# A change to a kernel

A Trainium2 kernel in raw Bass. Each change is traced through the code before it is run; then its result is given, and at the end why.

## The inputs

From the reference program:

~~~python
D_MODEL = 2048
BATCH = 1
SEQ = 256
DEPTH = 1
HEAD_DIM = 128
MIX_WIDTH = D_MODEL
A_WIDTH = MIX_WIDTH // 2
B_WIDTH = MIX_WIDTH - A_WIDTH
A_HEADS = A_WIDTH // HEAD_DIM
B_SUB_DIM = HEAD_DIM // 2
B_HEADS = B_WIDTH // (2 * B_SUB_DIM)
B_VDIM = 2 * B_SUB_DIM
IN_WIDTH = 3 * A_WIDTH + 3 * B_WIDTH
D_FF = 5632
ROPE_THETA = 500000.0
ROPE_FRACTION = 4
DILATED_PATTERNS = ((128, 1), (512, 4), (2048, 16))
Q_BLOCK = 128
EPS = 1e-6
kernel_name = "hybrid_dilated_diff_macaron_block"
_drawn_inputs = setup_inputs
def setup_inputs(seed: int = 0) -> dict:
    key = jax.random.key(seed)
    ks = jax.random.split(key, 20)
    f32 = jnp.float32
    def nrm(k, shape, scale):
        return jax.random.normal(k, shape, f32) * scale
    def gain(k, shape):
        return 1.0 + 0.02 * jax.random.normal(k, shape, f32)
    return {
        "x": jax.random.normal(ks[0], (BATCH, SEQ, D_MODEL), f32),
        "ffn1_norm": gain(ks[1], (DEPTH, D_MODEL)),
        "ffn1_w_in": nrm(ks[2], (DEPTH, D_MODEL, 2 * D_FF), D_MODEL ** -0.5),
        "ffn1_w_out": nrm(ks[3], (DEPTH, D_FF, D_MODEL), D_FF ** -0.5),
        "mix_norm": gain(ks[4], (DEPTH, D_MODEL)),
        "w_in": nrm(ks[5], (DEPTH, D_MODEL, IN_WIDTH), D_MODEL ** -0.5),
        "a_q_norm": gain(ks[6], (DEPTH, HEAD_DIM)),
        "a_k_norm": gain(ks[7], (DEPTH, HEAD_DIM)),
        "b_q_norm": gain(ks[8], (DEPTH, B_SUB_DIM)),
        "b_k_norm": gain(ks[9], (DEPTH, B_SUB_DIM)),
        "lambda_q1": nrm(ks[10], (DEPTH, B_SUB_DIM), 0.1),
        "lambda_k1": nrm(ks[11], (DEPTH, B_SUB_DIM), 0.1),
        "lambda_q2": nrm(ks[12], (DEPTH, B_SUB_DIM), 0.1),
        "lambda_k2": nrm(ks[13], (DEPTH, B_SUB_DIM), 0.1),
        "a_out_norm": gain(ks[14], (DEPTH, HEAD_DIM)),
        "b_out_norm": gain(ks[15], (DEPTH, B_VDIM)),
        "w_out": nrm(ks[16], (DEPTH, MIX_WIDTH, D_MODEL), MIX_WIDTH ** -0.5),
        "ffn2_norm": gain(ks[17], (DEPTH, D_MODEL)),
        "ffn2_w_in": nrm(ks[18], (DEPTH, D_MODEL, 2 * D_FF), D_MODEL ** -0.5),
        "ffn2_w_out": nrm(ks[19], (DEPTH, D_FF, D_MODEL), D_FF ** -0.5),
    }
def setup_inputs(seed=0):
    import zlib
    import numpy as np
    out = dict(_drawn_inputs(seed))
    spreads = {}
    factors = {'ffn1_norm': 4.724,
     'a_q_norm': 5.378,
     'a_k_norm': 5.477,
     'b_q_norm': 6.316,
     'b_k_norm': 5.483,
     'lambda_q1': 200.0,
     'a_out_norm': 99.676,
     'b_out_norm': 123.568,
     'ffn2_norm': 26.12,
     'lambda_q2': 59.568,
     'lambda_k2': 26.12}
    for name, (base, spread) in spreads.items():
        noise = np.random.default_rng([zlib.crc32(name.encode()), seed]).standard_normal(out[name].shape)
        drawn = base * np.exp(spread * noise) if base else spread * noise
        out[name] = __import__('jax').numpy.asarray(drawn.astype(out[name].dtype))
    for name, factor in factors.items():
        out[name] = (out[name] * factor).astype(out[name].dtype)
    return out
~~~

## The kernel

This version passes the check below. Parts that the changes do not touch are left out, as marked.

~~~python
from contextlib import ExitStack
import numpy as np
import concourse.bass as bass
from concourse import mybir
ALU = mybir.AluOpType
ACT = mybir.ActivationFunctionType
F32 = mybir.dt.float32
F32R = mybir.dt.float32r
I32 = mybir.dt.int32
AX_X = mybir.AxisListType.X
P = 128
SEQ = 256
# ... lines 13 to 17 left out
NC = 512
KT = 4
# ... lines 20 to 31 left out
UK = 2
PARTS_D = [KT] * (KD // KT)
UNITS_D = 2 * len(PARTS_D)
FFN_ITERS = FF // NC
# ... lines 36 to 38 left out
KS = 4
K_PLAIN = KD - 2 * KS
IN_LOOPS = FFN_ITERS - 1
IN_PAIRS = IN_LOOPS // 2
# ... lines 43 to 53 stand in the diff
B_HEADS = B_GROUPS * HEADS_C
SEG = 3 * len(PARTS_D)
S_BLOCKS = (2, 5, 8, 10)
# ... lines 57 to 62 left out
LONG_RAW = ((0, 0, 0), (0, 2, 0), (2, 0, 0), (TSLOT, 0, 1), (2, 2, 0), (1, 2, 0), (TSLOT, 0, 3), (1, 0, 2), (3, 0, 0),
            (3, 2, 0), (2, 0, 0), (0, 2, 4), (2, 2, 0), (3, 0, 0), (3, 2, 0))
SHORT_RAW = LONG_RAW[:X3] + ((3, 0, 0), (TSLOT, 0, 4), (3, 2, 0))
PERIODS = ((0, 0, (3, 4)), (0, 1, (6, 7)), (0, 2, (9, 10)), (1, 0, (0, 1)), (1, 1, (3,)), (1, 2, (4,)), (1, 3, (6,)))
N_LONG = 4
OUT_ENDS = OUT_FIRST + N_LONG * LONG + (len(PERIODS) - N_LONG) * SHORT
# ... lines 69 to 75 stand in the diff
    return OUT_FIRST + LONG * min(m, N_LONG) + SHORT * max(m - N_LONG, 0)
def out_source(v):
    if v < OUT_FIRST:
# ... lines 79 to 82 left out
    m = max(m for m in range(len(PERIODS)) if period_at(m) <= v)
    w = v - period_at(m)
    slot, k0, made = (LONG_RAW if m < N_LONG else SHORT_RAW)[w]
    late = m < N_LONG and w >= X5
    return slot, k0, 2 + m + (0 if slot < 2 else min(m, N_LONG) + late), made and 4 * m + made
PROJ_ORDER = [(c, j) for j in range(3) for c in (0, 1)] + [(2, 0), (2, 1), (2, 2), (0, 3), (1, 3), (2, 3)] + [(3, j) for j in range(4)]
PROJ_BANK = (0, 1, 2, 1)
LANDED = np.cumsum([[0] * RAW, [2 + IN_LOOPS] * RAW, OUT_LANDED, [GROUPS * SEG // RAW] * RAW, [len(PARTS_D)] * RAW,
                    [2 + IN_LOOPS] * RAW, OUT_LANDED], axis=0).tolist()
UNITS_IN = IN_FIRST + IN_LOOPS * IN_UNITS
UNIT = np.cumsum([0, UNITS_IN, OUT_UNITS, 2 * GROUPS * SEG, 8 * len(PARTS_D), UNITS_IN, OUT_UNITS]).tolist()
READS = np.cumsum([[0, 0, 0], [FFN_ITERS, 0, 0], [2, 2, 0], [6, 6, 0], [1, 2, 1], [FFN_ITERS, 0, 0], [2, 2, 0]], axis=0).tolist()
IN1, OUT1, QKV, PROJ, IN2, OUT2 = range(6)
# ... lines 96 to 118 left out
def hybrid_layer_kernel(nc, x, ffn1_norm, ffn1_w_in, ffn1_w_out, mix_norm, w_in, a_q_norm, a_k_norm, b_q_norm,
# ... lines 120 to 125 left out
    with ExitStack() as ctx:
        def sb(name, shape, dt=F32, stack=ctx):
            return stack.enter_context(nc.sbuf_tensor(name, shape, dt))
        def sem(name):
            return ctx.enter_context(nc.semaphore(name))
        cst = sb("cst", [P, P + N_ROPE])
        x_sb = sb("x_sb", [P, TT, D])
        rows = sb("rows", [P, 2, TT, NC])
# ... lines 134 to 153 left out
        with ExitStack() as sums:
            b_11 = sb("b_11", [P, KS, NC], F32, sums)
            s_hi = sb("s_hi", [P, 4, KS, P], F32R, sums)
            b_21 = sb("b_21", [P, KS, NC], F32, sums)
            b_22 = sb("b_22", [P, KS, NC], F32, sums)
            b_12 = sb("b_12", [P, KS, NC], F32, sums)
            t_1 = sb("t_1", [P, KS, NC], F32, sums)
            act_raw = sb("act_raw", [P, IN_LOOPS * KT, SEQ], F32, sums)
        s_raw = t_1[:, :, :].rearrange("p k (f s) -> p f k s", s=P)
# ... lines 163 to 193 left out
        acc = [ctx.enter_context(nc.psum_tensor(f"acc{i}", [P, TT, NC], F32)) for i in range(2)]
        turn = [ctx.enter_context(nc.psum_tensor(f"turn{i}", [P, TT * NC], F32)) for i in range(2)]
# ... lines 196 to 200 left out
        partial = [turn[1][:, i * NC:(i + 1) * NC] for i in range(2)]
        product = {1: partial[0], 5: partial[1], 6: turn[0][:, 0:NC], 7: turn[0][:, NC:2 * NC]}
        banks = acc + [turn[1][:, :].rearrange("p (t n) -> p t n", n=NC)]
        ident = cst[:, 0:P]
        at = P
        rope = []
        for half in (16, 8):
# ... lines 208 to 232 left out
        lo_ready = sem("lo_ready")
        units_used = sem("units_used")
# ... lines 235 to 244 left out
        act_hi_ready = sem("act_hi_ready")
        act_ready = sem("act_ready")
        s_raw_ready = sem("s_raw_ready")
# ... lines 248 to 253 stand in the diff
        u_added = sem("u_added")
        x_added = sem("x_added")
        up_ready = sem("up_ready")
# ... lines 257 to 288 left out
        def in_raw(piece):
            if piece < B11:
                return w_raw[:, piece, :, :]
            return {B11: b_11, B12: b_12, B21: b_21, B22: b_22, T1: t_1}[piece][:, :, :]
# ... lines 293 to 305 left out
        def _(sp):
            def load(src, col, k0, count, slot, freed=None):
                if freed is not None:
                    sp.wait_ge(lo_ready, freed)
# ... lines 310 to 317 left out
            def load_in(src, s_in, i, first=False, pieces=tuple(FREED)):
                base = UNIT[s_in] + IN_FIRST
                for piece in pieces:
                    if not first:
                        sp.wait_ge(lo_ready, i * IN_UNITS + (base + FREED[piece]))
                    elif piece < B11:
                        sp.wait_ge(lo_ready, UNIT[s_in] + 2 * (piece + len(PARTS_D) + 1))
                    elif s_in == IN2:
                        sp.wait_ge(units_used, UNIT[s_in])
                    up = piece in (U0, U1, B12, B22)
                    col = (0 if first else i * NC) + ((1 if first else 2) * NC + up * FF)
                    if piece in (B11, B12, B21, B22):
                        k0 = K_PLAIN + (KS if piece in (B21, B22) else 0)
                        sp.dma_start(in_raw(piece), src[:, k0:k0 + KS, bass.ds(col, NC)]
                                     ).then_inc(block_landed[piece - B11], 16)
                    else:
                        load(src, col, piece % 2 * KT, KT, piece)
            def ffn(w1, w2, s_in, s_out, gain):
                gate_up = tiled(w1)
                if s_in == IN2:
                    load_first(gate_up, s_in)
                    load_in(gate_up, s_in, 0, True)
                with sp.Fori(0, IN_LOOPS - 1) as i:
                    load_in(gate_up, s_in, i)
                down = tiled(w2)
                for slot in range(RAW):
                    load(down, slot // 2 * NC, slot % 2 * KT, KT, slot, UNIT[s_out] - IN_UNITS + FREED[slot])
                for m, (p, g, js) in enumerate(PERIODS[:N_LONG]):
# ... lines 346 to 353 left out
                if gain is not None:
                    sp.wait_ge(act_ready, ROUNDS)
                    sp.wait_ge(s_raw_ready, S_GROUPS)
                    sp.dma_start(gain_row[:, :], gain.to_broadcast([P, D])).then_inc(gain_landed, 16)
                a, b = 2 * NC, 3 * NC
                prev = UNIT[s_out] + period_at(N_LONG - 1)
                j, k = S_BLOCKS[PERIODS[N_LONG][1]] * KT, PERIODS[N_LONG][2][0] * KT
# ... lines 361 to 364 left out
                for m in range(N_LONG, len(PERIODS)):
                    at = UNIT[s_out] + period_at(m)
                    n = 0 if s_out == OUT1 else 1
# ... lines 368 to 374 stand in the diff
            gate_up1 = tiled(ffn1_w_in)
            half = NC // 2
            sp.dma_start(x_sb[:, :, 0:half], x_dram[:, :, 0:half]).then_inc(x_half_landed, 16)
            sp.dma_start(w_raw[:, 0, 0:UK, :], gate_up1[:, 0:UK, 0:NC]).then_inc(w_half_landed[0], 16)
            sp.dma_start(x_sb[:, :, half:NC], x_dram[:, :, half:NC]).then_inc(x_landed[0], 16)
            sp.dma_start(w_raw[:, 0, UK:KT, :], gate_up1[:, UK:KT, 0:NC]).then_inc(raw_landed[0], 16)
            for c in range(1, 4):
                cols = slice(c * NC, (c + 1) * NC)
                sp.dma_start(x_sb[:, :, cols], x_dram[:, :, cols]).then_inc(x_landed[c], 16)
                if c == 1:
                    sp.dma_start(w_raw[:, 1, 0:UK, :], gate_up1[:, KT:KT + UK, 0:NC]).then_inc(w_half_landed[1], 16)
                    sp.dma_start(w_raw[:, 1, UK:KT, :], gate_up1[:, KT + UK:2 * KT, 0:NC]).then_inc(raw_landed[1], 16)
                else:
                    load(gate_up1, 0, KT * c, KT, c)
            load_first(gate_up1, IN1, RAW, RAW + 2)
            load_in(gate_up1, IN1, 0, True, (B11, B12))
            load_first(gate_up1, IN1, RAW + 2, RAW + 3)
            load_in(gate_up1, IN1, 0, True, (B22, B21))
            load_first(gate_up1, IN1, RAW + 3)
            load_in(gate_up1, IN1, 0, True, (G0,))
            sp.dma_start(cst[:, P:P + N_ROPE], consts[:, P + TT * SEQ:N_CONST]).then_inc(const_landed, 16)
            for gain, dst in ((a_q_norm, g_aq), (a_k_norm, g_ak), (a_out_norm, g_ao), (b_out_norm, g_bo),
                              (b_q_norm, g_bq), (b_k_norm, g_bk)):
                sp.dma_start(dst, gain.to_broadcast([P, gain.shape[1]])).then_inc(const_landed, 16)
            for n, gain in enumerate((a_q_norm, a_k_norm)):
                sp.dma_start(gain_col[:, n:n + 1], gain.rearrange("o d -> d o")).then_inc(const_landed, 16)
            for n, gain in enumerate((b_q_norm, b_k_norm)):
                for c in range(2):
                    sp.dma_start(gain_col[SUB * c:SUB * (c + 1), TT + n:TT + n + 1],
                                 gain.rearrange("o d -> d o")).then_inc(const_landed, 16)
            for n, vec in enumerate((lambda_q1, lambda_k1, lambda_q2, lambda_k2)):
                sp.dma_start(lam_in[:, n, :], vec.to_broadcast([P, SUB])).then_inc(const_landed, 16)
            load_in(gate_up1, IN1, 0, True, (G1, U0, U1))
            ffn(ffn1_w_in, ffn1_w_out, IN1, OUT1, mix_norm)
            qkv_w = tiled(w_in)
            for g in range(GROUPS):
# ... lines 411 to 417 left out
                if g == 0:
                    sp.wait_ge(units_used, UNIT[QKV])
                    sp.dma_start(mask[:, :, :], consts[:, P:P + TT * SEQ]
                                 .rearrange("p (t s) -> p t s", t=TT)).then_inc(mask_landed, 16)
            sp.wait_ge(rows_ready, ROWS[R_MIX] - UNREADY)
            sp.dma_start(gain_row[:, :], ffn2_norm.to_broadcast([P, D])).then_inc(gain_landed, 16)
# ... lines 424 to 427 left out
            for c in range(3):
                wait_read(sp, OUT2, c)
                sp.dma_start(out_dram[:, :, c * NC:(c + 1) * NC],
                             x_sb[:, :, c * NC:(c + 1) * NC]).then_inc(stored, 16)
            for t in range(TT):
                sp.wait_ge(last_rows, t + 1)
                sp.dma_start(out_dram[:, t, 3 * NC:4 * NC], x_sb[:, t, 3 * NC:4 * NC]).then_inc(stored, 16)
            sp.wait_ge(stored, 80)
        @block.tensor
        def _(pe):
            def unit(u, k0, count, lhs, bank, first, last, halves=False):
                pe.wait_ge(lo_ready, u + 1)
# ... lines 440 to 450 left out
                mm.then_inc(units_used, 1)
# ... lines 452 to 484 left out
            def in_unit(s_in, u0, half, v, k0, bank, begun, stop):
                pe.wait_ge(lo_ready, u0 + v + 1)
# ... lines 487 to 494 left out
                mm.then_inc(units_used, 1)
            def form(s_in, u0, half, p, lhs, o, start, stop):
                for v in (p, p + 1):
                    pe.wait_ge(lo_ready, u0 + v + 1)
                    slot = (UNIT[s_in] + IN_FIRST + half * IN_UNITS + v) % RING
                    for kk in range(UK):
                        at = UK * (v - p) + kk
                        hi, lo = (a[:, at, :] for a in lhs)
                        nc.tensor.matmul(o, hi, w_hi[:, slot, kk, :], start=start and at == 0, stop=False)
                        nc.tensor.matmul(o, hi, w_lo[:, slot, kk, :], start=False, stop=False)
                        mm = nc.tensor.matmul(o, lo, w_hi[:, slot, kk, :], start=False, stop=stop and at == KS - 1)
                    mm.then_inc(units_used, 1)
            def block_of(half, t):
                k0 = K_PLAIN + half * KS
                return tuple(a[:, k0:k0 + KS, t * P:(t + 1) * P] for a in h)
# ... lines 510 to 518 left out
            def early_unit(v, split, count):
# ... lines 520 to 523 left out
                pe.wait_ge(lo_ready, v + 1)
                early_pass(v, w_lo, h_hi, range(UK)).then_inc(units_used, 1)
            def first_unit():
# ... lines 527 to 537 left out
                pe.wait_ge(lo_ready, 1)
                early_pass(0, w_lo, h_hi, range(1, UK)).then_inc(units_used, 1)
            def hidden_first(s_in, r0):
                u0 = UNIT[s_in]
                bank_wait(s_in, 0, 0)
                if s_in == IN1:
# ... lines 544 to 560 left out
            def hidden(s_in, i, half, r0, n):
                at = paired(i, half)
                u0 = at(IN_UNITS, UNIT[s_in] + IN_FIRST)
                bank_wait(s_in, 0, at(1, 1))
                for v in range(P1):
# ... lines 566 to 568 left out
                if s_in == IN2:
                    pe.wait_ge(bank_free[2], READS[s_in][2])
                form(s_in, u0, half, P1, block_of(0, 0), partial[0], True, True)
                form(s_in, u0, half, P5, sum_of(1), partial[1], True, True)
                in_unit(s_in, u0, half, UP0, 0, 1, False, False)
                form(s_in, u0, half, P2, block_of(1, 0), banks[0][:, 0, :], False, True)
                in_unit(s_in, u0, half, UP1, UK, 1, True, False)
# ... lines 576 to 584 stand in the diff
                pe.wait_ge(lo_ready, u + 1)
                slot = u % RING
                for kk in range(UK):
# ... lines 588 to 591 left out
                mm.then_inc(units_used, 1)
# ... lines 593 to 597 left out
            def period(s_out, n, m):
                p, g, js = PERIODS[m]
                u0 = UNIT[s_out] + period_at(m)
                j = S_BLOCKS[g]
                begin, end = g == 0, m in (N_LONG - 2, len(PERIODS) - 1)
# ... lines 603 to 608 left out
                if m == 0:
                    pe.wait_ge(partial_added, IN_LOOPS * (n + 1))
# ... lines 611 to 615 left out
                out_form(u0 + Q2, out_block(j, 1, 0), banks[0][:, 0, :], opens, False)
# ... lines 617 to 627 left out
                out_form(u0 + Q3, out_sum(g, 4), banks[1][:, 0, :], opens, False)
# ... lines 629 to 758 left out
            ffn(IN1, OUT1, ROWS[R_FFN1], 0, False)
# ... lines 760 to 779 left out
            ffn(IN2, OUT2, ROWS[R_FFN2], 1, True)
        @block.scalar
        def _(act):
            def split_hi(stage, first, last, parts):
                for v in range(first, last):
# ... lines 785 to 788 left out
                    if u >= RING:
                        act.wait_ge(units_used, u - RING + 1)
# ... lines 791 to 793 left out
            def split_in_hi(s_in, i, half, n, first, last):
                at = paired(i, half)
                for v in range(first, last):
# ... lines 797 to 803 stand in the diff
                        act.wait_ge(block_landed[piece - B11], at(16, (IN_LOOPS * n + 1) * 16))
                    act.wait_ge(units_used, at(IN_UNITS, UNIT[s_in] + IN_FIRST + v - RING + 1))
                    slot = (UNIT[s_in] + IN_FIRST + half * IN_UNITS + v) % RING
                    nc.scalar.activation(w_hi[:, slot, :, :], in_raw(piece)[:, k0:k0 + UK, :],
                                         ACT.Copy).then_inc(hi_ready, 1)
            def split_out_hi(s_out, n, first, last):
                for v in range(first, last):
# ... lines 811 to 817 stand in the diff
                    src = t_raw if slot == TSLOT else w_raw[:, slot, k0:k0 + UK, :]
                    nc.scalar.activation(w_hi[:, u % RING, :, :], src, ACT.Copy).then_inc(hi_ready, 1)
# ... lines 820 to 837 left out
            def copy_partial(s_in, at):
                act.wait_ge(units_used, at(IN_UNITS, UNIT[s_in] + IN_FIRST + P1 + 2))
                nc.scalar.activation(rows[:, 0, 0, :], partial[0], ACT.Copy).then_inc(partial_copied, 1)
# ... lines 841 to 843 left out
            def round_act(j):
                src = act_raw[:, KT * j:KT * (j + 1), :] if j < IN_LOOPS else act_last
# ... lines 846 to 849 left out
            def round_in_sums(n):
                act.wait_ge(s_raw_ready, S_GROUPS * n + 1)
                nc.scalar.activation(s_hi[:, :, :, :], s_raw, ACT.Copy).then_inc(s_hi_ready, 1)
            def round_sums(n, g):
                act.wait_ge(s_raw_ready, S_GROUPS * n + 2 + g)
                nc.scalar.activation(h_hi[:, 4 * g:4 * g + 4, :], s_out_rows, ACT.Copy).then_inc(s_hi_ready, 1)
            def copy_m1(s_out, n, p, m):
# ... lines 857 to 863 stand in the diff
                act.wait_ge(bank_free[0], at(1, READS[s_in][0] + 2))
                for t in range(TT):
                    s = nc.scalar.activation(rows[:, 0, t, :], rows[:, 0, t, :], ACT.Silu, scale=rstd[:, t:t + 1])
# ... lines 867 to 881 left out
            def ffn(s_in, s_out, r0, n, updated, final):
# ... lines 883 to 904 left out
                act.wait_ge(units_used, UNIT[s_in] + UNITS_D)
                for t in range(TT):
                    s = nc.scalar.activation(rows[:, 0, t, :], acc[0][:, t, :], ACT.Silu, scale=rstd[:, t:t + 1])
# ... lines 908 to 971 left out
            def copy_chunk(q):
                g, kind = divmod(q, 3)
                act.wait_ge(units_used, UNIT[QKV] + UNITS_D * (q + 1))
# ... lines 975 to 1077 left out
            ffn(IN1, OUT1, ROWS[R_FFN1], 0, lambda: act.wait_ge(x_landed[3], 16), False)
# ... lines 1079 to 1109 left out
            ffn(IN2, OUT2, ROWS[R_FFN2], 1, lambda: wait_read(act, PROJ, 3), True)
        @block.vector
        def _(dve):
            chain = [0]
            def link(ins):
                chain[0] += 1
                ins.then_inc(dve_chain, 1)
                dve.wait_ge(dve_chain, chain[0])
            def split_lo(stage, first, last, parts):
                for v in range(first, last):
# ... lines 1120 to 1123 left out
                    nc.vector.tensor_tensor(w_lo[:, slot, 0:count, :], w_raw[:, v // 2 % RAW, k0:k0 + count, :],
                                            w_hi[:, slot, 0:count, :].bitcast(F32),
                                            ALU.subtract).then_inc(lo_ready, 1)
            def split_in_lo(s_in, i, half, first, last):
                at = paired(i, half)
                for v in range(first, last):
                    piece, k0 = IN_RAW[v % IN_UNITS]
                    slot = (UNIT[s_in] + IN_FIRST + half * IN_UNITS + v) % RING
                    dve.wait_ge(hi_ready, at(IN_UNITS, UNIT[s_in] + IN_FIRST + v + 1))
                    nc.vector.tensor_tensor(w_lo[:, slot, :, :], in_raw(piece)[:, k0:k0 + UK, :],
                                            w_hi[:, slot, :, :].bitcast(F32), ALU.subtract).then_inc(lo_ready, 1)
            def split_out_lo(s_out, first, last):
                for v in range(first, last):
# ... lines 1137 to 1140 left out
                    nc.vector.tensor_tensor(w_lo[:, u % RING, :, :], src, w_hi[:, u % RING, :, :].bitcast(F32),
                                            ALU.subtract).then_inc(lo_ready, 1)
            def weight_sum(o, a, b, op):
                nc.vector.tensor_tensor(o, a, b, op).then_inc(sum_ready, 1)
            def turn_split_lo(r, dst_hi, dst_lo, k, pair):
                dve.wait_ge(turn_hi, r + 1)
                nc.vector.tensor_tensor(dst_lo[:, bass.ds(k, 4), :], turn4[pair],
                                        dst_hi[:, bass.ds(k, 4), :].bitcast(F32),
                                        ALU.subtract).then_inc(turn_split, 1)
# ... lines 1150 to 1158 left out
            def inverse_root(y, src, width, done=None, count=0):
                n = y.shape[1]
                mean, square, bits = root[:, 0:n], root[:, 16:16 + n], root[:, 32:32 + n].bitcast(I32)
                link(nc.vector.tensor_scalar(mean, src, 1.0 / width, EPS, ALU.mult, ALU.add))
                link(nc.vector.tensor_scalar(bits, mean.bitcast(I32), 1, None, ALU.arith_shift_right))
                link(nc.vector.tensor_scalar(y.bitcast(I32), bits, -1, ROOT_MAGIC, ALU.mult, ALU.add))
                for step in range(3):
                    link(nc.vector.tensor_tensor(square, y, y, ALU.mult))
                    link(nc.vector.scalar_tensor_tensor(square, square, -0.5, mean, ALU.mult, ALU.mult))
                    last = nc.vector.scalar_tensor_tensor(y, square, 1.5, y, ALU.add, ALU.mult)
                    if step < 2 or done is None:
                        link(last)
# ... lines 1171 to 1173 left out
            def norm_factor(n):
                dve.wait_ge(x_squared, 8 * (n + 1))
                link(nc.vector.tensor_reduce(rstd[:, :], sumsq[:, :, :], AX_X, ALU.add))
                inverse_root(rstd[:, :], rstd[:, :], D, rstd_ready, n + 1)
                if n != 1:
                    link(nc.vector.tensor_scalar(half_rstd[:, :], rstd[:, :], 0.5, None, ALU.mult))
            def gain_x(r, c, turned):
# ... lines 1181 to 1183 left out
                nc.vector.tensor_tensor(rows[:, xg_at[c], :, :], x_sb[:, :, cols],
                                        gain_row[:, cols].unsqueeze(1).to_broadcast([P, TT, NC]),
                                        ALU.mult).then_inc(rows_ready, 1)
            def add(o, psum, other):
                return nc.vector.tensor_tensor(o, psum, other, ALU.add)
            def round_act(n, j):
# ... lines 1190 to 1193 left out
                src = act_raw[:, k, :] if j < IN_LOOPS else act_last
                nc.vector.tensor_tensor(act_lo[:, k, :], src, act_hi[:, k, :].bitcast(F32),
                                        ALU.subtract).then_inc(act_ready, 1)
            def hidden(s_in, i, half, n, ending=False):
                at = paired(i, half)
                u0 = UNIT[s_in] + IN_FIRST
                sums, copies, done = SUMS * n, 3 * IN_LOOPS * n, IN_LOOPS * n + 1
# ... lines 1201 to 1232 stand in the diff
                if ending:
                    round_act(n, 1)
                split_in_lo(s_in, i, half, 24, 26)
                dve.wait_ge(units_used, at(IN_UNITS, u0 + IN_UNITS))
                add(rows[:, 1, :, :], acc[1][:, :, :], rows[:, 1, :, :]).then_inc(up_ready, 1)
                dve.wait_ge(up_ready, at(1, done))
                dve.wait_ge(gated, at(1, done))
                nc.vector.tensor_tensor(rows[:, 0, :, :], rows[:, 0, :, :], rows[:, 1, :, :],
                                        ALU.mult).then_inc(rows_ready, 1)
            def activation_wide(first, last):
                wide = rows[:, :, :, :].rearrange("p b t n -> p (b t n)").rearrange("p (k s) -> p k s", s=SEQ)
                to, k = slice(KS * first, KS * last), slice(K_PLAIN + KS * first, K_PLAIN + KS * last)
# ... lines 1245 to 1250 stand in the diff
                link(nc.vector.tensor_tensor(raw[:, 1], raw[:, 0], a_11, ALU.subtract))
                nc.vector.tensor_tensor(raw[:, 3], a_12, raw[:, 1], ALU.subtract).then_inc(s_raw_ready, 1)
            def out_sums(n, g):
# ... lines 1254 to 1258 left out
                src = act_raw[:, k0:k0 + KT, :] if S_BLOCKS[g] < IN_LOOPS else act_last
                activation_sums(s_out_raw, *(src[:, UK * half:UK * (half + 1), t * P:(t + 1) * P]
                                             for half in range(2) for t in range(TT)))
            def split_out_sums(n, g):
                dve.wait_ge(s_hi_ready, S_GROUPS * n + 2 + g)
                k = slice(4 * g, 4 * g + 4)
                nc.vector.tensor_tensor(h_lo[:, k, :], s_out_rows, h_hi[:, k, :].bitcast(F32),
                                        ALU.subtract).then_inc(s_ready, 1)
            def split_sums(n):
                dve.wait_ge(s_hi_ready, S_GROUPS * n + 1)
                nc.vector.tensor_tensor(s_lo[:, :, :, :], s_raw, s_hi[:, :, :, :].bitcast(F32),
                                        ALU.subtract).then_inc(s_ready, 1)
            def update_x(stage, c, units):
                dve.wait_ge(units_used, UNIT[stage] + units)
                bank = place(stage, c)[0]
                for t in range(TT):
                    o = x_sb[:, t, c * NC:(c + 1) * NC]
                    by = 1.0 if stage == PROJ else half_rstd[:, t:t + 1]
                    s = nc.vector.scalar_tensor_tensor(o, banks[bank][:, t, :], by, o, ALU.mult, ALU.add)
                s.then_inc(bank_free[bank], 1)
                wait_read(dve, stage, c)
            def ffn(s_in, s_out, r0, n, final):
                if n == 0:
# ... lines 1282 to 1285 left out
                    activation_wide(0, 1)
                    split_lo(s_in, 7, 8, PARTS_D)
# ... lines 1288 to 1294 stand in the diff
                    split_sums(n)
                    split_lo(s_in, 16, 20, PARTS_D)
                    lambda_sums()
                else:
                    split_lo(s_in, 4, 8, PARTS_D)
                    turn_split_lo(r0 - 1, h_hi, h_lo, 12, 0)
                    norm_factor(2 * n)
# ... lines 1302 to 1308 stand in the diff
                dve.wait_ge(bank_free[0], READS[s_in][0] + 1)
                dve.wait_ge(units_used, UNIT[s_in] + 2 * UNITS_D)
                nc.vector.tensor_tensor(rows[:, 0, :, :], acc[1][:, :, :], rows[:, 0, :, :], ALU.mult).then_inc(rows_ready, 1)
# ... lines 1312 to 1317 left out
            def last_update(stage, c):
                bank = place(stage, c)[0]
                for t in range(TT):
                    if t == 0:
                        dve.wait_ge(first_half, 1)
                    else:
                        dve.wait_ge(units_used, UNIT[stage] + OUT_UNITS)
                    o = x_sb[:, t, c * NC:(c + 1) * NC]
                    nc.vector.scalar_tensor_tensor(o, banks[bank][:, t, :], half_rstd[:, t:t + 1], o,
# ... lines 1327 to 1333 stand in the diff
                dve.wait_ge(raw_landed[1], 16 * (LANDED[s_out][1] + 2 + m))
                if m > N_LONG:
                    dve.wait_ge(lo_ready, at - SHORT + SHORT_Q4 + 1)
                weight_sum(t_raw, b_12, b_11, ALU.subtract)
# ... lines 1338 to 1343 left out
                dve.wait_ge(sum_ready, made + 1)
                weight_sum(b_12, b_22, b_12, ALU.subtract)
                dve.wait_ge(lo_ready, at + Q5 + 1)
                weight_sum(t_raw, b_22, t_raw, ALU.subtract)
                split_out_lo(s_out, u0 + Q3, u0 + X3)
                dve.wait_ge(sum_ready, made + 3)
            def long_period(s_out, n, m, x1, x5, x6, x7, x8):
                u0, at = period_at(m), UNIT[s_out] + period_at(m)
                b_21 = w_raw[:, 0, UK:KT, :]
                begin_products(s_out, n, m, x1)
                dve.wait_ge(lo_ready, at + Q2 + 1)
                weight_sum(b_21, b_21, t_raw, ALU.subtract)
# ... lines 1356 to 1364 left out
            def short_period(s_out, n, m):
                u0, at = period_at(m), UNIT[s_out] + period_at(m)
                begin_products(s_out, n, m, nothing)
                dve.wait_ge(lo_ready, at + Q6 + 1)
                weight_sum(t_raw, w_raw[:, 0, UK:KT, :], t_raw, ALU.subtract)
# ... lines 1370 to 1372 left out
            def down(s_out, r0, n, final):
                r = r0 + FFN_ITERS
                done = 8 * n
                def add_m6(p, m):
                    u0 = UNIT[s_out] + period_at(m)
                    dve.wait_ge(m1_copied, 2 * n + p + 1)
                    dve.wait_ge(units_used, u0 + Q6 + 1)
                    add(rows[:, p, 1, :], product[6], rows[:, p, 0, :]).then_inc(u_added, 1)
                    dve.wait_ge(u_added, done + 4 * p + 1)
                    if p:
                        dve.wait_ge(lo_ready, u0 + SHORT_Q4 + 1)
                    add(rows[:, 1 - p, 0, :], product[5], rows[:, p, 1, :]).then_inc(u_added, 1)
                def add_m7(p, m):
                    dve.wait_ge(units_used, UNIT[s_out] + period_at(m) + Q7 + 1)
                    add(rows[:, p, 1, :], product[7], rows[:, p, 1, :]).then_inc(u_added, 1)
                    dve.wait_ge(u_added, done + 4 * p + 2)
                    add(rows[:, 1 - p, 1, :], product[7], rows[:, 1 - p, 0, :]).then_inc(u_added, 1)
# ... lines 1390 to 1454 left out
            def lambda_sums():
# ... lines 1456 to 1458 left out
                nc.vector.tensor_reduce(lam[:, 0:2], lam_prod[:, :, :], AX_X, ALU.add).then_inc(lam_sums, 1)
# ... lines 1460 to 1464 left out
            def scale_qk(m):
# ... lines 1466 to 1470 left out
                nc.vector.tensor_reduce(ss.rearrange("p (t h) -> p t h", t=TT),
                                        squares[:, :, :].rearrange("p t (h d) -> p t h d", d=width),
                                        AX_X, ALU.add).then_inc(qk_summed, 1)
# ... lines 1474 to 1546 left out
            nc.vector.tensor_tensor(w_lo[:, 0, 0, :], w_raw[:, 0, 0, :], w_hi[:, 0, 0, :].bitcast(F32),
                                    ALU.subtract).then_inc(first_split, 1)
            dve.wait_ge(hi_ready, 1)
            nc.vector.tensor_tensor(w_lo[:, 0, 1, :], w_raw[:, 0, 1, :], w_hi[:, 0, 1, :].bitcast(F32),
                                    ALU.subtract).then_inc(lo_ready, 1)
# ... lines 1552 to 1559 left out
            split_lo(IN1, 4, 5, PARTS_D)
            scale_norm(2)
            ffn(IN1, OUT1, ROWS[R_FFN1], 0, False)
# ... lines 1563 to 1600 left out
            ffn(IN2, OUT2, ROWS[R_FFN2], 1, True)
        @block.gpsimd
        def _(pool):
            chain = [0]
            def link(ins):
# ... lines 1606 to 1611 stand in the diff
            pool.wait_ge(ident_ready, 1)
            pool.wait_ge(const_landed, 16 * 17)
            nc.gpsimd.memset(gain_col[0:HD // 4, 0:2], 1.0).then_inc(col_ready, 1)
# ... lines 1615 to 1620 stand in the diff
                for kind, gain in enumerate(norms):
                    g_1, g_2 = (gain[:, half * n:half * (n + 1)].unsqueeze(1).to_broadcast([P, TT, half]) for n in range(2))
                    for n, (f, g) in enumerate(((cos, g_1), (sin, g_2), (cos, g_2), (sin, g_1))):
                        s = nc.gpsimd.tensor_tensor(turns[:, kind, n, :, :], f, g, ALU.mult)
            link(s)
            for m in range(2 * GROUPS):
# ... lines 1627 to 1636 left out
                for n, v in enumerate((x1, x2, x2, x1)):
                    f = turns[:, kind, n, :, :].unsqueeze(2).to_broadcast([P, TT, heads, half])
                    s = nc.gpsimd.tensor_tensor(temps[n], v, f, ALU.mult)
# ... lines 1640 to 1645 stand in the diff
def kernel(**inputs):
    import concourse.bacc as bacc
    from concourse.bass_utils import run_bass_kernel_spmd
# ... lines 1649 to 1657 left out
~~~

## The check

Each version is built for the chip and then run in the instruction-level simulator with its race detector on. The run must end, and the outputs must be finite and agree with the reference within bounds. A version can fail by a data race, a semaphore race, a deadlock, NaN or inf, wrong values, a read of memory that it has not written, or a refusal by the build. The simulator fills memory that was never written with NaN and refuses most reads of bytes that still belong to an earlier tile.

## Change 1, to the kernel above

~~~diff
--- before.py
+++ after.py
@@ -43,11 +43,12 @@
 IN_FIRST = 16
 G0, G1, U0, U1, B11, B12, B21, B22, T1 = range(9)
 IN_RAW = ((G0, 0), (G0, 2), (G1, 0), (G1, 2), (B11, 0), (B11, 2), (T1, 0), (T1, 2), (U0, 0), (B21, 0), (B21, 2),
-          (U0, 2), (T1, 0), (T1, 2), (B22, 0), (B22, 2), (B21, 0), (B21, 2), (B12, 0), (B12, 2), (U1, 0), (U1, 2))
+          (U0, 2), (T1, 0), (T1, 2), (B22, 0), (B22, 2), (B12, 0), (B12, 2), (B21, 0), (B21, 2), (U1, 0), (U1, 2))
 IN_UNITS = len(IN_RAW)
-P1, P5, UP0, P2, UP1, P6, P3, P4, P7, UP2 = 4, 6, 8, 9, 11, 12, 14, 16, 18, 20
-SUM_OF = {P5: 1, P5 + 1: 1, P6: 3, P6 + 1: 3, P4: 4, P4 + 1: 4, P7: 2, P7 + 1: 2}
-FREED = {G0: 2, G1: 4, B11: 6, U0: 12, B22: 16, B21: 18, B12: 20, U1: 22}
+P1, P5, UP0, P2, UP1, P6, P3, P7, P4, UP2 = 4, 6, 8, 9, 11, 12, 14, 16, 18, 20
+SUM_OF = {P5: 1, P5 + 1: 1, P6: 3, P6 + 1: 3, P7: 2, P7 + 1: 2}
+IN_SUMS = 3
+FREED = {G0: 2, G1: 4, B11: 6, U0: 12, B22: 16, B12: 18, B21: 20, U1: 22}
 assert 2 * IN_UNITS % RING == 0 and K_PLAIN == 2 * KT and IN_LOOPS == 2 * IN_PAIRS and KS == KT
 B_GROUPS = 2
 HEADS = GROUPS * HEADS_C
@@ -69,7 +70,7 @@
 OUT_UNITS = OUT_ENDS + 8
 END_SLOTS = (2, 0, 1, 3)
 OUT_LANDED = [2 + len(PERIODS)] * 2 + [2 + len(PERIODS) + N_LONG] * 2
-SUMS = 4 * IN_LOOPS + 4 * len(PERIODS)
+SUMS = IN_SUMS * IN_LOOPS + 4 * len(PERIODS)
 ROUNDS = FFN_ITERS
 S_GROUPS = 1 + len(S_BLOCKS)
 def period_at(m):
@@ -248,6 +249,7 @@
         s_hi_ready = sem("s_hi_ready")
         s_ready = sem("s_ready")
         sum_ready = sem("sum_ready")
+        full_sum_landed = sem("full_sum_landed")
         partial_copied = sem("partial_copied")
         partial_added = sem("partial_added")
         m1_copied = sem("m1_copied")
@@ -368,7 +370,7 @@
                     ending = m == len(PERIODS) - 1
                     j, k = (ENDS[1] * KT, ENDS[0] * KT) if ending else (S_BLOCKS[PERIODS[m + 1][1]] * KT, PERIODS[m + 1][2][0] * KT)
                     load(down, a, k, KT, 2, at + X2 + 1)
-                    sp.wait_ge(sum_ready, SUMS * n + 4 * (IN_LOOPS + m + 1))
+                    sp.wait_ge(sum_ready, SUMS * n + IN_SUMS * IN_LOOPS + 4 * (m + 1))
                     load(down, a, j, KT, 0)
                     load(down, b, k if ending else j, KT, 1, at + Q7 + 1)
                     load(down, b, j if ending else k, KT, 3, at + SHORT_X4 + 1)
@@ -576,9 +578,9 @@
                 pe.wait_ge(partial_copied, at(3, 3 * IN_LOOPS * n + 1))
                 form(s_in, u0, half, P6, sum_of(2), partial[0], True, True)
                 form(s_in, u0, half, P3, sum_of(4), banks[1][:, 0, :], False, False)
-                form(s_in, u0, half, P4, block_of(1, 1), banks[0][:, 1, :], False, True)
                 pe.wait_ge(partial_copied, at(3, 3 * IN_LOOPS * n + 2))
                 form(s_in, u0, half, P7, sum_of(3), partial[0], True, True)
+                form(s_in, u0, half, P4, block_of(1, 1), banks[0][:, 1, :], False, True)
                 for v in range(UP2, IN_UNITS):
                     in_unit(s_in, u0, half, v, UK * (v - UP2 + 2), 1, True, v == IN_UNITS - 1)
             def out_form(u, lhs, o, start, stop):
@@ -797,7 +799,9 @@
                     later, w = divmod(v, IN_UNITS)
                     piece, k0 = IN_RAW[w]
                     if w in SUM_OF:
-                        act.wait_ge(sum_ready, at(4, SUMS * n + SUM_OF[w]))
+                        act.wait_ge(sum_ready, at(IN_SUMS, SUMS * n + SUM_OF[w] + IN_SUMS * later))
+                    elif w in (P4, P4 + 1):
+                        act.wait_ge(full_sum_landed, at(16, 16 * (IN_LOOPS * n + 1 + later)))
                     elif piece < B11:
                         act.wait_ge(raw_landed[piece], at(16, (LANDED[s_in][piece] + later + 3) * 16))
                     else:
@@ -811,7 +815,7 @@
                     u = UNIT[s_out] + v
                     slot, k0, landed, made = out_source(v)
                     if made:
-                        act.wait_ge(sum_ready, SUMS * n + 4 * IN_LOOPS + made)
+                        act.wait_ge(sum_ready, SUMS * n + IN_SUMS * IN_LOOPS + made)
                     else:
                         act.wait_ge(raw_landed[slot], (LANDED[s_out][slot] + landed) * 16)
                     act.wait_ge(units_used, u - RING + 1)
@@ -857,7 +861,7 @@
                 if p:
                     act.wait_ge(s_ready, S_GROUPS * (n + 1))
                 else:
-                    act.wait_ge(sum_ready, SUMS * n + 4 * (IN_LOOPS + m + 1))
+                    act.wait_ge(sum_ready, SUMS * n + IN_SUMS * IN_LOOPS + 4 * (m + 1))
                 act.wait_ge(units_used, UNIT[s_out] + period_at(m) + Q1 + 1)
                 nc.scalar.activation(rows[:, p, 0, :], product[1], ACT.Copy).then_inc(m1_copied, 1)
             def silu(s_in, at):
@@ -1201,32 +1205,29 @@
                 landed = at(16, (IN_LOOPS * n + 1) * 16)
                 dve.wait_ge(block_landed[B11 - B11], landed)
                 dve.wait_ge(block_landed[B12 - B11], landed)
-                weight_sum(t_1[:, :, :], b_12[:, :, :], b_11[:, :, :], ALU.subtract)
+                weight_sum(t_1[:, :, :], b_12[:, :, :], b_11[:, :, :], ALU.add)
                 split_in_lo(s_in, i, half, 4, 5)
                 dve.wait_ge(block_landed[B22 - B11], landed)
-                dve.wait_ge(sum_ready, at(4, sums + 1))
-                weight_sum(b_12[:, :, :], b_22[:, :, :], b_12[:, :, :], ALU.subtract)
+                dve.wait_ge(sum_ready, at(IN_SUMS, sums + 1))
+                weight_sum(b_12[:, :, :], b_22[:, :, :], b_12[:, :, :], ALU.add)
                 split_in_lo(s_in, i, half, 5, 9)
                 dve.wait_ge(lo_ready, at(IN_UNITS, u0 + P5 + 2))
-                weight_sum(t_1[:, :, :], b_22[:, :, :], t_1[:, :, :], ALU.subtract)
-                split_in_lo(s_in, i, half, 9, 14)
-                dve.wait_ge(sum_ready, at(4, sums + 3))
-                dve.wait_ge(lo_ready, at(IN_UNITS, u0 + P2 + 2))
-                weight_sum(b_21[:, :, :], b_21[:, :, :], t_1[:, :, :], ALU.subtract)
-                split_in_lo(s_in, i, half, 14, 18)
+                weight_sum(t_1[:, :, :], b_22[:, :, :], t_1[:, :, :], ALU.add)
+                split_in_lo(s_in, i, half, 9, 17)
                 dve.wait_ge(units_used, at(IN_UNITS, u0 + P6 + 2))
                 dve.wait_ge(partial_copied, at(3, copies + 1))
                 add(rows[:, 1, 0, :], partial[0], rows[:, 0, 0, :]).then_inc(partial_copied, 1)
-                split_in_lo(s_in, i, half, 18, 22)
+                split_in_lo(s_in, i, half, 17, 21)
                 dve.wait_ge(units_used, at(IN_UNITS, u0 + P7 + 2))
                 dve.wait_ge(partial_copied, at(3, copies + 2))
                 add(rows[:, 0, 1, :], partial[0], rows[:, 1, 0, :]).then_inc(partial_copied, 1)
-                add(rows[:, 1, 0, :], partial[1], rows[:, 1, 0, :])
+                nc.vector.tensor_tensor(rows[:, 1, 0, :], partial[1], rows[:, 1, 0, :], ALU.subtract)
                 dve.wait_ge(partial_copied, at(3, copies + 3))
-                add(rows[:, 1, 1, :], partial[1], rows[:, 0, 1, :]).then_inc(partial_added, 1)
+                nc.vector.tensor_tensor(rows[:, 1, 1, :], partial[1], rows[:, 0, 1, :],
+                                        ALU.subtract).then_inc(partial_added, 1)
                 if ending:
                     round_act(n, 0)
-                split_in_lo(s_in, i, half, 22, 23)
+                split_in_lo(s_in, i, half, 21, 23)
                 dve.wait_ge(partial_added, at(1, done))
                 add(rows[:, 0, :, :], acc[0][:, :, :], rows[:, 0, :, :]).then_inc(bank_free[0], 1)
                 split_in_lo(s_in, i, half, 23, 24)
@@ -1245,6 +1246,11 @@
                 link(nc.vector.tensor_tensor(wide[:, to, :], h_hi[:, k, :].bitcast(F32), h_lo[:, k, :].bitcast(F32),
                                              ALU.add))
                 return [wide[:, KS * half:KS * (half + 1), t * P:(t + 1) * P] for half in range(2) for t in range(TT)]
+            def signed_sums(raw, a_11, a_21, a_12, a_22):
+                link(nc.vector.tensor_tensor(raw[:, 0], a_21, a_22, ALU.subtract))
+                nc.vector.tensor_tensor(raw[:, 2], a_11, a_21, ALU.subtract)
+                link(nc.vector.tensor_tensor(raw[:, 1], raw[:, 0], a_11, ALU.subtract))
+                nc.vector.tensor_tensor(raw[:, 3], a_12, raw[:, 1], ALU.add).then_inc(s_raw_ready, 1)
             def activation_sums(raw, a_11, a_21, a_12, a_22):
                 link(nc.vector.tensor_tensor(raw[:, 0], a_22, a_21, ALU.add))
                 nc.vector.tensor_tensor(raw[:, 2], a_11, a_21, ALU.subtract)
@@ -1288,7 +1294,7 @@
                     dve.wait_ge(turn_split, 4)
                     blocks = activation_wide(1, 2)
                     split_lo(s_in, 8, 10, PARTS_D)
-                    activation_sums(s_raw, *blocks)
+                    signed_sums(s_raw, *blocks)
                     split_lo(s_in, 10, 11, PARTS_D)
                     norm_factor(2 * n)
                     split_lo(s_in, 11, 16, PARTS_D)
@@ -1302,7 +1308,7 @@
                     split_lo(s_in, 8, 10, PARTS_D)
                     blocks = activation_wide(0, 2)
                     split_lo(s_in, 10, 11, PARTS_D)
-                    activation_sums(s_raw, *blocks)
+                    signed_sums(s_raw, *blocks)
                     split_lo(s_in, 11, 12, PARTS_D)
                     split_sums(n)
                     split_lo(s_in, 12, 20, PARTS_D)
@@ -1327,7 +1333,7 @@
                                                    ALU.mult, ALU.add).then_inc(last_rows, 1)
             def begin_products(s_out, n, m, x1):
                 u0, at = period_at(m), UNIT[s_out] + period_at(m)
-                made = SUMS * n + 4 * (IN_LOOPS + m)
+                made = SUMS * n + IN_SUMS * IN_LOOPS + 4 * m
                 b_11, b_12, b_22 = w_raw[:, 0, 0:UK, :], w_raw[:, 1, 0:UK, :], w_raw[:, 1, UK:KT, :]
                 split_out_lo(s_out, u0 + Q1, u0 + Q2)
                 dve.wait_ge(raw_landed[0], 16 * (LANDED[s_out][0] + 2 + m))
@@ -1606,6 +1612,11 @@
                 chain[0] += 1
                 ins.then_inc(pool_chain, 1)
                 pool.wait_ge(pool_chain, chain[0])
+            def full_sums(s_in, n):
+                for i in range(IN_LOOPS):
+                    pool.wait_ge(lo_ready, UNIT[s_in] + IN_FIRST + IN_UNITS * i + P2 + 2)
+                    pool.wait_ge(sum_ready, SUMS * n + IN_SUMS * i + 3)
+                    nc.gpsimd.dma_start(b_21[:, :, :], t_1[:, :, :], accum_op=ALU.add).then_inc(full_sum_landed, 16)
             nc.gpsimd.memset(ident, 1.0).then_inc(ones_set, 1)
             pool.wait_ge(ones_set, 1)
             nc.gpsimd.affine_select(ident, ident, [[-1, P]], ALU.is_equal, 0.0, 0, 1).then_inc(ident_ready, 1)
@@ -1615,6 +1626,7 @@
             for c in range(2):
                 nc.gpsimd.memset(gain_col[SUB * c:SUB * c + SUB // 4, 2:4], 1.0).then_inc(col_ready, 1)
             pool.wait_ge(col_ready, 3)
+            full_sums(IN1, 0)
             pool.wait_ge(units_used, UNIT[QKV])
             for turns, (cos, sin), norms in ((turns_a, rope[0], (g_aq, g_ak)), (turns_b, rope[1], (g_bq, g_bk))):
                 half = turns.shape[4]
@@ -1640,6 +1652,7 @@
                 link(s)
                 nc.gpsimd.tensor_tensor(x1, temps[0], temps[1], ALU.subtract)
                 nc.gpsimd.tensor_tensor(x2, temps[2], temps[3], ALU.add).then_inc(qk_normed, 1)
+            full_sums(IN2, 1)
 _INS = ["x", "ffn1_norm", "ffn1_w_in", "ffn1_w_out", "mix_norm", "w_in", "a_q_norm", "a_k_norm", "b_q_norm",
         "b_k_norm", "lambda_q1", "lambda_k1", "lambda_q2", "lambda_k2", "a_out_norm", "b_out_norm", "w_out",
         "ffn2_norm", "ffn2_w_in", "ffn2_w_out"]
~~~

### Trace

1. The diff, in order.
   - `IN_RAW`: units 16,17 become B12 and 18,19 become B21. P7=16, P4=18, `FREED` B12:18, B21:20, and P4 leaves `SUM_OF`.
   - `IN_SUMS = 3`; `SUMS`, an SP wait and several ACT waits are recounted.
   - New semaphore `full_sum_landed`.
   - PE runs P7 before P4.
   - ACT units 18,19 wait on `full_sum_landed`.
   - DVE `hidden`: three sums turn to ADD, the fourth goes, split ranges move, two combines subtract.
   - `signed_sums` replaces `activation_sums` for `s_raw`.
   - Pool `full_sums` issues an accumulating DMA from `t_1` into `b_21`, in IN1 and IN2.

2. Does the algebra hold? New weights are T1=B12+B11, T3=B22+B12, T2=B22+B12+B11 and T4=B21+T2. Activation sums are S1=a21-a22, S2=S1-a11, S3=a11-a21 and S4=a12+S2. This is the Winograd form with B12, B21, a12, a22 and the up column negated. M1, M2, M6 and M7 keep their sign; M5 and M3 come out negated against that form. So up t0 = M5-(M1+M6)+M3: the code takes `partial[1]` minus `rows[:, 1, 0, :]`, and acc[1] holds M3. Up t1 = M5-(M1+M6+M7) is `partial[1]` minus `rows[:, 0, 1, :]`. Gate t1 = M1+M6+M7+a22·T4, with both factors positive. Gate t0 = M1+a12·B21. All four agree.

3. `signed_sums`: `raw[:, 1]` reads `raw[:, 0]` after a `link`, and `raw[:, 3]` reads `raw[:, 1]` after a `link`. Operand order is half 0 t0, half 0 t1, half 1 t0, half 1 t1, matching a_11, a_21, a_12, a_22.

4. `sum_ready` counts. Trip 0, n=0: values 1, 2, 3; T1 for P5 waits 1, B12 for P7 waits 2, T1 for P6 waits 3. Trip 4 gives 13, 14, 15; trip 9 gives 28, 29, 30 (FFN_ITERS = 5632/512 = 11, so IN_LOOPS 10). The out phase begins at 30 and its `made` is 30+4m. `SUMS` is 30+28=58, and the n=1 waits start from 58. The counts agree at each printed place.

5. Who orders the DMA's accesses? It waits `lo_ready` at u0+11, so units 9 and 10 (raw B21) are split on DVE, and on ACT before that. It waits `sum_ready` 3i+3, so `t_1` holds T2. The load of `b_21` was awaited by ACT through `block_landed` before unit 9. ACT reads units 18,19 after `full_sum_landed` reaches 16(10n+i+1): 16, 80, 160, then 176 for n=1 trip 0. DVE splits them after `hi_ready`. The third sum, the last DVE write of `t_1`, precedes the DMA. P6 units 12,13 and the DMA both only read it.

6. Can `t_1` or `b_21` be overwritten under the DMA? The next trip's first sum stands behind `split_in_lo` of units 18,19 on DVE, whose `hi_ready` came after the DMA landed. SP reloads B21 at `lo_ready` 20, which is unit 19's split. Only one such DMA is in flight, as the next needs the next trip's unit 10. The Trainium skill's "DMA: Bandwidth & Descriptors" warns that an accumulate protects nothing between its read and write; these waits keep every other access out. The same page gives accumulation to GpSimd-issued DMAs and a CCE maximum of 2048 elements; a partition here has 4·512 = 2048, both fp32.

7. Other reloads: B22 is released at 16, behind the third sum on DVE. B12 is released at 18, after units 16,17. B11 is released at 6, after the first sum. The key order of `FREED` follows rising counts, so SP does not invert.

8. Does DVE read acc[0] before P4 ends? The old last wait was P7+2=20, past P4. Now it is `units_used` u0+18, while P4 is units 18,19. Between that wait and `add(rows[:, 0, :, :], acc[0]...)` stands `split_in_lo(..., 21, 23)`. Unit 22 needs `hi_ready`, and ACT made it after `units_used` ≥ u0+22-RING+1. With RING=4 that is 19, which would leave unit 19 open. RING is on a left-out line.

9. RING can be bounded. `2 * IN_UNITS % RING == 0` allows 1, 2, 4, 11, 22, 44. One slot of `w_hi` plus `w_lo` is 2·2·512·4 = 8 KiB. Live together in the hidden phase, per partition: `x_sb` 16, `rows` 8, `w_raw` 32 (four slots), h hi and lo 32, the four b blocks 32, `t_1` 8, `s_hi` 8, `s_lo` 8, `act_raw` 40: 184 KiB. RING=4 adds 32 and makes 216, above the about 208 usable in the skill's "SBUF — State Buffer". RING=2 makes 200. So the wait is at least u0+21, which covers units 18,19 and 20. The acc[0] read is ordered, through the ring rather than a named wait.

10. Liveness with RING=2. DVE splits through 16 before waiting for P6: unit 16 needs 15 used, and PE reaches 16 used without the first add. PE then waits `partial_copied` 2, supplied by that add. DVE splits 17 to 20: unit 20 needs 19 used, and PE passes P7 and unit 18 once split. Unit 22 needs 21 used, and unit 20 is already split. ACT's wait for the DMA depends on unit 10 and sum 3, both earlier on DVE. No cycle appears in the printed lines.

11. PSUM: P7 overwrites `partial[0]` only after the first add. P4 writes acc[0] while DVE reads the two `partial` banks, which are different banks. `partial[1]` keeps its readers within the same trip, before `partial_added`.

12. Pool order: `full_sums(IN1, 0)` stands after the const waits, whose loads SP issues before its loop, and before the QKV wait. `full_sums(IN2, 1)` follows the qk loop. The new semaphore has one issuer, with increments of 16 in strict turn. The moved P4 now forms after P7, with unchanged start and stop flags.

13. Weighing: no fault follows from the printed lines. The riskiest new access is the DVE read of acc[0] after P4 moved; unit 22's ring wait in `split_in_hi` closes it if RING is 2, as the space bound indicates. The accumulating DMA is closed by `full_sum_landed` and `lo_ready`. The forecast is a pass, with the hidden RING as the remaining doubt.

Verdict before the run: it passes the check (chance of passing: 80 in 100).

### Result

The version failed with a data race.

~~~text
PsumBankConflict: PSUM bank conflict (core 0): DVE READ(acc0) and the earlier PE WRITE(acc0) both use PSUM bank 1, partitions 0-31, and nothing orders them: the earlier instruction is PE instruction #411 and engine DVE is only synchronized with PE instructions through #405.
Prior Instruction I-1144 :  PE Matmult out=[dt.float32@acc0_set+512:[[1024, 128], [1, 512]]] in=[dt.float32r@w_hi_set+3584:[[4096, 128], [1, 512]], dt.float32r@h_lo_set+3968:[[4096, 128], [1, 128]]] start_tensor_calc=False stop_tensor_calc=True tile_size=(128, 128) tile_position=(0, 0)  update:S[units_used]++1
Current Instruction I-9541 : DVE TensorTensor wait:S[partial_added]>=R[DVE_tmp_9538] out=[dt.float32@rows_set:[[2048, 128], [1, 1024]]] in=[dt.float32@acc0_set:[[1024, 128], [1, 1024]], dt.float32@rows_set:[[2048, 128], [1, 1024]]] op=AluOpType.add  update:S[bank_free0]++1
~~~

## Trying a fix

Step 8 found this; step 9 dismissed it wrongly. The message's `w_hi` row of 4096 is RING=4 slots of 1024. Six matmuls per unit make #405 unit 18's last and #411 unit 19's. The `acc[0]` read needs `units_used` u0+P4+2 explicitly.

~~~diff
--- before.py
+++ after.py
@@ -1229,4 +1229,5 @@
                     round_act(n, 0)
                 split_in_lo(s_in, i, half, 21, 23)
+                dve.wait_ge(units_used, at(IN_UNITS, u0 + P4 + 2))
                 dve.wait_ge(partial_added, at(1, done))
                 add(rows[:, 0, :, :], acc[0][:, :, :], rows[:, 0, :, :]).then_inc(bank_free[0], 1)
~~~

The wait covers all of P4 before DVE reads `acc[0]`, whatever RING is. It cannot block: units 18 and 19 are split earlier on DVE, and the `partial_copied` count before P7 is already given. No count or space changes. The remaining risk is a second fault, most likely around the accumulating DMA, whose printed waits appear to cover `t_1` and `b_21`. A pass is likely. Chance of passing: 85 in 100.

The patched version passed the check.

The run confirms that the added wait orders `acc[0]` behind unit 19, and that no further fault stops this check; the patched version was not run on a chip. It cures the fault with no order beyond need, since u0+20 is the first count that covers P4. It gives up only the unsafe overlap of that read with P4's last unit. The `acc[1]` read needs no such mending: it already waits for `u0 + IN_UNITS`.

## Why change 1 failed

The deciding rule is in the code, which counts a unit in `units_used` when its last matmul completes, and in the Trainium skill's "PSUM — Partial Sum Buffer": a TensorE write and a VectorE read in one bank × quadrant at once raise an error, and the read can return wrong data. A chip is therefore exposed; that harm was not run.

Before the change, DVE's wait on `u0 + P7 + 2` meant u0+20 and covered P4 at units 16 and 17. After it the same wait means u0+18, and with RING=4 unit 22's ring wait raises that only to u0+19, so unit 19 stays unordered. `partial_added` comes from DVE itself and adds no PE order.

The trace in hindsight. Step 8 had the exact hazard: "With RING=4 that is 19, which would leave unit 19 open." Step 9 then argued it away by "RING can be bounded", adding up SBUF to 216 KiB and holding that against about 208.

The printed code pointed the other way. The assert is `2 * IN_UNITS % RING == 0`, and the printed slot formulas of the hidden phase add `half * IN_UNITS`. If RING were 1, 2, 11 or 22, it would divide IN_UNITS = 22, and the half term would change nothing. Only 4 and 44 give it a purpose, and 44 slots at the trace's own 8 KiB cannot fit.

Step 10 traced liveness with the wrong RING, so its ring counts of 15, 19 and 21 should be 13, 17 and 19; the patched version ran to the end. Step 13 repeated the false bound.

To carry over. When products are reordered on PE, recompute for each PSUM reader the last unit that writes its bank and the `units_used` value it has reached, directly or through another engine's ring wait. Do not let a space sum alone choose the ring depth; test it against the slot arithmetic too.
